# A change to a kernel

A Trainium2 kernel in Tile. Each change is traced through the code before it is run; then its result is given, and at the end why.

## The inputs

From the reference program:

~~~python
D_MODEL = 1024
BATCH = 1
SEQ = 1024
DEPTH = 1
DSA_PATTERNS = ((128, 1), (512, 4), (2048, 16))
DSA_GROUPS = 3
DSA_HEADS = 8
DSA_HEAD_DIM = 64
DSA_WIDTH = DSA_HEADS * DSA_HEAD_DIM
DSA_BLOCK = 128
ROPE_THETA = 10000.0
GDN_HEADS = 8
GDN_KEY_DIM = 64
GDN_VAL_DIM = 64
GDN_K_WIDTH = GDN_HEADS * GDN_KEY_DIM
GDN_V_WIDTH = GDN_HEADS * GDN_VAL_DIM
GDN_CONV = 4
GDN_CHUNK = 64
NORM_EPS = 1e-6
IN_SIZES = (
    DSA_GROUPS * 3 * DSA_WIDTH,
    DSA_WIDTH,
    2 * GDN_K_WIDTH + GDN_V_WIDTH,
    GDN_V_WIDTH,
    GDN_HEADS,
    GDN_HEADS,
    D_MODEL,
    D_MODEL,
)
IN_WIDTH = sum(IN_SIZES)
kernel_name = 'hybrid_dilated_attn_gated_deltanet_block'
_drawn_inputs = setup_inputs
def setup_inputs(seed: int = 0) -> dict:
    key = jax.random.key(seed)
    ks = jax.random.split(key, 12)
    f32 = jnp.float32
    x = jax.random.normal(ks[0], (BATCH, SEQ, D_MODEL), f32)
    norm_w = 1.0 + 0.05 * jax.random.normal(ks[1], (DEPTH, D_MODEL), f32)
    w_in = jax.random.normal(ks[2], (DEPTH, D_MODEL, IN_WIDTH), f32) * D_MODEL ** -0.5
    conv_w = jax.random.normal(ks[3], (DEPTH, GDN_CONV, 2 * GDN_K_WIDTH + GDN_V_WIDTH), f32) * GDN_CONV ** -0.5
    a_log = jnp.log(jax.random.uniform(ks[4], (DEPTH, GDN_HEADS), f32, 1.0, 16.0))
    dt_bias = 0.5 * jax.random.normal(ks[5], (DEPTH, GDN_HEADS), f32)
    gdn_norm_w = 1.0 + 0.05 * jax.random.normal(ks[6], (DEPTH, GDN_VAL_DIM), f32)
    w_up_a = jax.random.normal(ks[7], (DEPTH, DSA_WIDTH, D_MODEL), f32) * DSA_WIDTH ** -0.5
    w_up_b = jax.random.normal(ks[8], (DEPTH, GDN_V_WIDTH, D_MODEL), f32) * GDN_V_WIDTH ** -0.5
    w_out = jax.random.normal(ks[9], (DEPTH, D_MODEL, D_MODEL), f32) * D_MODEL ** -0.5
    final_norm_w = 1.0 + 0.05 * jax.random.normal(ks[10], (D_MODEL,), f32)
    return {'x': x, 'norm_w': norm_w, 'w_in': w_in, 'conv_w': conv_w, 'a_log': a_log,
            'dt_bias': dt_bias, 'gdn_norm_w': gdn_norm_w, 'w_up_a': w_up_a, 'w_up_b': w_up_b,
            'w_out': w_out, 'final_norm_w': final_norm_w}
def setup_inputs(seed=0):
    import zlib
    import numpy as np
    out = dict(_drawn_inputs(seed))
    spreads = {}
    factors = {'gdn_norm_w': 3.654}
    for name, (base, spread) in spreads.items():
        noise = np.random.default_rng([zlib.crc32(name.encode()), seed]).standard_normal(out[name].shape)
        drawn = base * np.exp(spread * noise) if base else spread * noise
        out[name] = jnp.asarray(drawn.astype(out[name].dtype))
    for name, factor in factors.items():
        out[name] = (out[name] * factor).astype(out[name].dtype)
    return out
~~~

## The kernel

This version passes the check below. Parts that the changes do not touch are left out, as marked.

~~~python
from contextlib import ExitStack
from itertools import zip_longest
import numpy as np
import concourse.bass as bass
import concourse.tile as tile
from concourse import mybir
from concourse._compat import with_exitstack
F32 = mybir.dt.float32
F16 = mybir.dt.float16
BF16 = mybir.dt.bfloat16
AF = mybir.ActivationFunctionType
ALU = mybir.AluOpType
AX = mybir.AxisListType
PSUM = bass.MemoryType.PSUM
S = 1024
# ... lines 16 to 18 left out
H_SCALE = 16.0
W_SCALE = 256.0
P_SCALE = 1.0 / (H_SCALE * W_SCALE)
# ... lines 22 to 25 left out
U_GATE = 28
def att_unit(g, hs, what):
    return U_ATT + (g * 2 + hs) * 3 + what
def gdn_unit(hb, what):
    return U_GDN + hb * 3 + what
RUNS = 32
RUNS7 = 28
SEVENS = ([att_unit(g, hs, w) for g in (1, 0) for hs in range(2) for w in range(2)]
          + [U_GATE + i for i in (0, 6, 7)] + [U_Z + i for i in range(4)])
SOLVE_LATER = 1500
SILU = ((1, 2), (0, 0), (1, 0))
ATT_LEAD = 4
ATT_PACE = (2, 2, 1)
ATT_PACE_LAST = (2, 1, 1)
V_LAG = 14
K_LAG = 4
Q_LAG = (14, 4)
Q_SUMS = (8, 3)
PACE = (4, 3)
UW_LAG = (12, (10, 4), 6)
STATE_LAG = 6
# ... lines 47 to 54 stand in the diff
GM_LAG = 2
BA_LAG = 8
PG_LAG = 20
PG_GAP = 6
WO_FIRST = 14
WO_LAG = 24
SIG_AHEAD = 2
PAIR_TICKS = 4
M_LAG = 12
@with_exitstack
def hybrid_block(ctx: ExitStack, tc: tile.TileContext, A):
    nc = tc.nc
    V, SC, PE, GP = nc.vector, nc.scalar, nc.tensor, nc.gpsimd
    def STT(out, in0, scalar, in1, op0, op1, eng=None):
        (eng or V).scalar_tensor_tensor(out, in0, scalar, in1, op0=op0, op1=op1)
    def TT(out, in0, in1, op, eng=None):
        (eng or V).tensor_tensor(out, in0, in1, op)
    ctx.enter_context(tc.manual_schedule(engines={nc.tensor.engine}))
    base = ctx.enter_context(tc.tile_pool(name="base", bufs=1))
    ps = ctx.enter_context(tc.tile_pool(name="ps", bufs=1, space=PSUM))
    def bank(tag, bufs):
        return ps.tile([128, 512], F32, name=f"ps_{tag}", tag=tag, bufs=bufs)
    start = [ctx.enter_context(ExitStack()) for _ in range(2)]
    wst = ctx.enter_context(tc.tile_pool(name="wst", bufs=1))
# ... lines 79 to 85 left out
    def load_xt(t, c):
        cs = slice(512 * c, 512 * c + 512)
# ... lines 88 to 99 left out
    ident = part(128)
    normw = part(KT)
    later = part(128)
# ... lines 103 to 121 left out
    V.tensor_scalar(nw16, normw, H_SCALE, None, op0=ALU.mult)
# ... lines 123 to 129 left out
    def load_w(src, c, n=256, eng=None):
        st = wst.tile([128, 4, n], F32, name="wstage", tag="wstage", bufs=2)
        (eng or nc.gpsimd).dma_start(out=st, in_=src[c])
# ... lines 133 to 135 left out
    def w_lo(st, hi, lo, c):
        STT(lo[:, 4 * c:4 * c + 4], st, W_SCALE, hi[:, 4 * c:4 * c + 4], ALU.mult, ALU.subtract)
    def w_tile(n):
        return wst.tile([128, KT, 256], F16, name=n, tag=n, bufs=2)
    def unit_tiles():
        return [w_tile(n) for n in ("whi", "wlo")]
    def mm3_steps(out, w, mov, ks=range(KT), first=True, last=True):
# ... lines 143 to 145 left out
        for i, k in enumerate(ks):
            PE.matmul(out, lhsT=wh(k), rhs=mh(k), start=first and i == 0, stop=False, skip_group_check=True)
            PE.matmul(out, lhsT=wh(k), rhs=ml(k), start=False, stop=False, skip_group_check=True)
            last_pe[0] = PE.matmul(out, lhsT=wl(k), rhs=mh(k), start=False, stop=last and i == len(ks) - 1,
# ... lines 150 to 154 left out
    def proj(w, ct, hf, out):
        hi, lo = w
        p = bank("mm", 3)
        cs, ts = slice(ct * 128, ct * 128 + 128), slice(hf * 512, hf * 512 + 512)
# ... lines 159 to 165 left out
    class Feed:
        def __init__(self):
            self.units, self.done, self.cur, self.late, self.now = [], set(), None, [], 0
        def add(self, name, src, gen):
            self.units.append((name, src, gen))
        def later(self, n, fn):
            self.late.append((self.now + n, fn))
        def ahead(self, i, left):
            if i < len(self.units):
                src = self.units[i][1]
                steps = [src.load] + [lambda n=n: src.split(n) for n in range(src.SPLITS)]
                busy = isinstance(self.units[i - 1][1], Seven)
                for at, fn in zip(src.AFTER_SEVEN if busy else src.AFTER, steps):
# ... lines 179 to 186 left out
        def step(self):
            if self.cur is None:
                if len(self.done) == len(self.units):
                    return False
                _, src, gen = self.units[len(self.done)]
                for n in range(src.SPLITS):
                    src.split(n)
                self.cur, self.left = gen(src.blocks), src.RUNS
# ... lines 195 to 220 left out
    class Normal:
        SPLITS, RUNS, AFTER, AFTER_SEVEN = 2, RUNS, (0, 8, 14), (1, 18, 21)
        def __init__(self, src):
            self.src, self.blocks, self.st, self.split_done = src, [], None, 0
        def load(self):
            if self.st is None:
                with tc.high_priority():
                    self.st = [load_w(self.src, c) for c in range(2)]
# ... lines 229 to 237 left out
    class Seven:
        SPLITS, RUNS, AFTER, AFTER_SEVEN = 4, RUNS7, (0, 20, 27), (1, 14, 20, 26)
        PAIRS = (("11", "11+21"), ("11+21+22", "12"), ("21+22", "22"), ("11+12+21+22",))
        def __init__(self, unit):
            self.src, self.blocks, self.part, self.split_done = A["w7"][SEVENS.index(unit)], [], {}, 0
        def load(self):
            if self.part:
                return
            with tc.high_priority():
                for n in range(2):
                    st = wst.tile([128, 4, 256], F32, name="wstage", tag="wstage", bufs=2)
                    st = st.rearrange("p a b -> p (a b)").rearrange("p (s n) -> p s n", n=512)
                    nc.gpsimd.dma_start(out=st, in_=self.src[n])
                    for j in range(2):
                        self.part["11 21 22 12".split()[2 * n + j]] = st[:, j]
        def split(self, n):
# ... lines 254 to 258 left out
            for b, name in enumerate(self.PAIRS[n]):
# ... lines 260 to 265 left out
                STT(t[:, b, 1], self.part[name], W_SCALE, t[:, b, 0], ALU.mult, ALU.subtract)
                self.blocks.append([t[:, b, x].rearrange("p (k c) -> p k c", c=128) for x in (0, 1)])
# ... lines 268 to 271 left out
    def by_token(g):
        def product(n, w, p, first):
            for i in range(4):
                def rows(x):
# ... lines 276 to 278 left out
                for _ in mm3_steps(p[:, 128 * i:128 * i + 128], [rows(x) for x in mov7[n]],
# ... lines 280 to 283 left out
    def seven_products(blocks, out, product=by_channel):
# ... lines 285 to 290 left out
        def copy(dst, src):
            with tc.high_priority():
                SC.copy(dst, src)
        y, rest = [], []
        def seed_y():
            y.append(bank("mm", 3))
            copy(y[0], x)
        def keep():
            rest.append(wst.tile([128, 512], F32, name="x7", tag="x7", bufs=1))
            copy(rest[0], q)
        yield from step(0, x, seed_y, True)
        yield from step(1, q, keep, True)
        yield from step(2, x, lambda: copy(q, x))
# ... lines 304 to 307 left out
    feed = Feed()
# ... lines 309 to 315 left out
    def add_squares(i, acc, c):
        eng = V
        for k in (4 * c, 4 * c + 2):
            dst = acc if k == 0 else sp.tile([128, 2, 256], F32, name="sq", tag="sq", bufs=2)
            SC.activation(dst, xs[i][:, k:k + 2], AF.Square)
            if k:
                TT(acc, acc, dst, ALU.add, eng)
        if c:
            TT(acc[:, 0], acc[:, 0], acc[:, 1], ALU.add, eng)
    def new_acc(i):
        return xt[:, i, 0:512].rearrange("p (a b) -> p a b", a=2)
    def rstd(i, acc):
        pr = bank("G", 2)
        for tt in range(2):
            PE.matmul(pr[:, tt:tt + 1], lhsT=acc[:, 0, tt * 128:tt * 128 + 128], rhs=ones[:, 0:1],
# ... lines 331 to 334 left out
        TT(diag, ident[:, None, :].to_broadcast([128, 2, 128]), r[:, :, None].to_broadcast([128, 2, 128]), ALU.mult)
    def spread(i):
        pb = bank("G", 2)
        PE.matmul(pb[:, :256], lhsT=ones, rhs=diag.rearrange("p a b -> p (a b)"), start=True, stop=True)
        return pb
    def scale_x(i, pb, c, eng=None):
        for k in range(4 * c, 4 * c + 4):
            x = xs[i][:, k]
            STT(x, x, nw16[:, k:k + 1], pb[:, :256], ALU.mult, ALU.mult, eng)
    def split_h(i, c, n=4):
        for k in range(4 * c, 4 * c + 4, n):
            x, hl = xs[i][:, k:k + n], [h[:, k:k + n, i * 256:i * 256 + 256] for h in (h_hi, h_lo)]
            SC.copy(hl[0], x)
            TT(hl[1], x, hl[0], ALU.subtract)
    def quarter(p, w, ct, i):
        cs, ts = slice(ct * 128, ct * 128 + 128), slice(i * 256, i * 256 + 256)
# ... lines 351 to 357 left out
        SC.activation(s0, s0, AF.Identity, bias=epsc, scale=1.0 / D)
        SC.activation(s1, s1, AF.Sqrt, bias=s0, scale=1.0 / D)
        V.reciprocal(s1, s1)
    def scale_rows(t):
        for c in range(2):
            x = xt[:, t, 512 * c:512 * c + 512]
            STT(x, x, ss[:, 2 * t + 1:2 * t + 2], nwr[c], ALU.mult, ALU.mult)
    def turn_rows(t):
        pts = [bank("G", 2), bank("G", 2)]
        for k in range(KT):
            PE.transpose(pts[k // 4][:, k % 4 * 128:k % 4 * 128 + 128], xt[:, t, 128 * k:128 * k + 128], ident)
        return pts
    def split_rows(t, pts, cs=(0, 1)):
        for c in cs:
            p = pts[c].rearrange("p (k n) -> p k n", k=4)
            hi, lo = [h[:, 4 * c:4 * c + 4, t * 128:t * 128 + 128] for h in (h_hi, h_lo)]
            SC.activation(hi, p, AF.Copy, scale=H_SCALE)
            STT(lo, p, H_SCALE, hi, ALU.mult, ALU.subtract)
    def rows_product(ps_, w, t, c):
        ts = slice(t * 128, t * 128 + 128)
        for a, b in ((0, h_hi), (0, h_lo), (1, h_hi)):
            for ct in range(2):
                for k in range(4 * c, 4 * c + 4):
                    PE.matmul(ps_[ct][:, ts], lhsT=w[a][:, k, ct * 128:ct * 128 + 128], rhs=b[:, k, ts],
                              start=(a == 0 and b is h_hi and t == 0 and k == 0), stop=(a == 1 and k == KT - 1),
                              skip_group_check=True)
    src = [A["w"][att_unit(2, 0, i)] for i in range(2)]
    w_first = [unit_tiles(), unit_tiles()]
    stage = [load_w(src[0], c, eng=nc.sync) for c in range(2)]
# ... lines 387 to 390 left out
    stage += [load_w(src[1], c, eng=nc.sync) for c in range(2)]
# ... lines 392 to 397 left out
    with tc.manual_schedule(engines={nc.vector.engine, nc.scalar.engine}):
        wq, wk = w_first
        q, k = qk
        TT(nwd, ident[:, None, :].to_broadcast([128, KT, 128]), normw[:, :, None].to_broadcast([128, KT, 128]), ALU.mult)
        nwr = [bank("mm", 3), bank("O", 1)]
        for c in range(2):
            PE.matmul(nwr[c], lhsT=ones0, rhs=nwd[:, 4 * c:4 * c + 4].rearrange("p a b -> p (a b)"), start=True, stop=True)
# ... lines 405 to 435 left out
        acc = [new_acc(0), new_acc(1)]
        for c in range(2):
            add_squares(2, acc[0], c)
        split_rows(3, pts)
        rows_product(k, wk, 0, 1)
        rstd(2, acc[0])
        for c in range(2):
            add_squares(3, acc[1], c)
# ... lines 444 to 449 left out
        rstd(3, acc[1])
# ... lines 451 to 461 left out
        V.tensor_copy(ident_b, ident)
# ... lines 463 to 468 left out
    oa_d = tc.dram_tile([4, 128, S], F32, name="oa_d")
    dram = {}
    for g in (1, 2):
        for hs in range(2):
            dram[g, hs] = tc.dram_tile([S, 264], F32, name=f"og{g}{hs}")
# ... lines 474 to 476 left out
    att = ctx.enter_context(ExitStack())
    ap = att.enter_context(tc.tile_pool(name="att", bufs=1, side="right"))
# ... lines 479 to 491 left out
    def rope_evict(g, x, p, ct, offset=None, rest=None):
        by = lambda y: y.rearrange("p (n r) -> p n r", r=DIL[g])
        x = x[:, ct].rearrange("p (r n) -> p n r", r=DIL[g])
        with tc.high_priority(offset=offset):
            if rest is None:
                SC.copy(x, by(p))
            else:
                STT(x, by(p), -1.0, by(rest), ALU.mult, ALU.subtract)
    def rope_half(g, pt, hf, x, offset=0):
        d = DIL[g]
        ts = slice(hf * 512, hf * 512 + 512)
        with tc.high_priority(offset=offset):
            cos, sin = [tabs[g][:, i:i + 1, ts].to_broadcast([128, 2, 512]) for i in range(2)]
# ... lines 505 to 507 left out
            TT(t[:, 0], t[:, 0], x[:, 1], ALU.subtract)
            TT(t[:, 1], t[:, 1], x[:, 0], ALU.add)
            nn = 512 // d
            src = t.rearrange("p a (r n) -> p a r n", r=d)
            dst = [pt[l].rearrange("p a (r n) -> p a r n", r=d)[:, :, :, hf * nn:hf * nn + nn] for l in "hl"]
            SC.copy(dst[0], src)
            TT(dst[1], src, dst[0], ALU.subtract)
    def rope_out(pt, pieces):
        with tc.high_priority():
            for name, dst, r0, _ in pieces:
                for hd in range(4):
                    nc.sync.dma_start(out=dst[r0:r0 + 32, hd], in_=pt[name[1]][32 * hd:32 * hd + 32, "AB".index(name[0])])
# ... lines 520 to 524 left out
    def rope_unit(g, tiles, what):
        def start():
            load_tabs(g)
            pt = rope_tiles()
            pieces = pieces_of(tiles(), what)
            x, n = {}, [0]
            def out(c, hf, p, rest=None):
# ... lines 532 to 535 left out
                if not first:
                    rope_half(g, pt, hf, x[hf])
                n[0] += 1
                if n[0] == 4:
                    rope_out(pt, pieces)
# ... lines 541 to 549 left out
    def rope_first(g, ws, pieces):
        pts = [rope_tiles(), {n: ap.tile([128, 2, S], F16, name=f"pk{n}", tag="V" + n, bufs=2) for n in "hl"}]
        def half(pt, banks, hf, *offset):
# ... lines 553 to 555 left out
            rope_half(g, pt, hf, x, *offset)
        for pt, banks in zip(pts, qk):
            half(pt, banks, 0, 0)
# ... lines 559 to 566 left out
        for pt, banks in zip(pts, ab):
            half(pt, banks, 1)
        for pt, pc in zip(pts, pieces):
            rope_out(pt, pc)
# ... lines 571 to 583 left out
    def v_unit(g, tiles):
# ... lines 585 to 588 left out
        def gen(w):
            wh, wl = w
            Vh, Vl = start()
            for jj in range(4):
                p = bank("mm", 3)
                for u in range(2):
                    j = 2 * jj + u
                    for i, _ in enumerate(mm3_steps(
                            p[:, u * 256:u * 256 + 256], (lambda k: tok(g, h_hi, k, j), lambda k: tok(g, h_lo, k, j)),
                            (lambda k: wh[:, k], lambda k: wl[:, k]), first=(u == 0))):
                        if u == 1 and i == KT - 1:
                            with tc.high_priority():
                                vh = Vh[:, 2 * jj:2 * jj + 2].rearrange("p a b -> p (a b)")
                                vl = Vl[:, 2 * jj:2 * jj + 2].rearrange("p a b -> p (a b)")
                                SC.activation(vh, p, AF.Copy, scale=H_SCALE * P_SCALE)
                                STT(vl, p, H_SCALE * P_SCALE, vh, ALU.mult, ALU.subtract)
                        if i % 2:
                            yield
        def gen7(w):
            vs = start()
            def out(c, hf, p, rest):
                cs = slice(128 * c, 128 * c + 128)
                vh, vl = [v[:, 4 * hf:4 * hf + 4, cs] if g == 0 else
                          v.rearrange("p (r h) c -> p r h c", h=2)[:, :, hf, cs] for v in vs]
                p = p.rearrange("p (i c) -> p i c", c=128)
                with tc.high_priority():
                    if rest is not None:
                        rest = rest.rearrange("p (i c) -> p i c", c=128)
                        x = rope_room()[:, 0].rearrange("p (i c) -> p i c", c=128)
                        STT(x, p, -1.0, rest, ALU.mult, ALU.subtract)
                        p = x
                    SC.activation(vh, p, AF.Copy, scale=H_SCALE * P_SCALE)
                    STT(vl, p, H_SCALE * P_SCALE, vh, ALU.mult, ALU.subtract)
            yield from seven_products(w, out, by_token(g))
        return gen, gen7
    cexp = 0.125 / (H_SCALE * H_SCALE)
# ... lines 625 to 631 stand in the diff
        else:
            new_osb = lambda j: ap.tile([128, 264], F32, name="osb", tag="osb", bufs=4)
        def blocks(j):
            if g == 2:
                return [j]
            first = j == 0 if g == 0 else j % 2 == 0
            return [j] if first else [j - 1, j]
        def scores(s):
            j, par = steps[s]
            kb = blocks(j)
            nk = len(kb)
            mask = amask[:, 256 - 128 * nk:256] if g < 2 else amask[:, 256:384]
            if par == 0:
                osbs[j] = new_osb(j)
            osb = osbs[j]
            psc = bank("S", 2)
            ks = slice(kb[0] * 128, kb[0] * 128 + 128 * nk)
            qs = slice(j * 128, j * 128 + 128)
            for u in range(2):
                hd = 2 * u + par
                out = psc[:, u * 256:u * 256 + 128 * nk]
                PE.matmul(out, lhsT=Qh[:, hd, qs], rhs=K[:, hd, ks], start=(u == 0), stop=False,
                          skip_group_check=True)
                PE.matmul(out, lhsT=Ql[:, hd, qs], rhs=K[:, hd, ks], start=False, stop=True,
                          skip_group_check=True)
            P = ap.tile([128, 2, 256], F32, name="sm", tag="sm", bufs=2)
            Ps[s] = P
            for u in range(2):
                hd = 2 * u + par
                with tc.high_priority():
                    V.tensor_tensor_reduce(P[:, u, :128 * nk], psc[:, u * 256:u * 256 + 128 * nk], mask,
                                           -cexp, -NEG, ALU.add, ALU.min, accum_out=osb[:, 256 + hd:257 + hd])
            for u in range(2):
                hd = 2 * u + par
                SC.activation(P[:, u, :128 * nk], P[:, u, :128 * nk], AF.Exp, bias=osb[:, 256 + hd:257 + hd],
                              scale=-1.0, accum_out=osb[:, 260 + hd:261 + hd])
        def turn(s):
            nk = len(blocks(steps[s][0]))
            P = Ps.pop(s)
            pt = bank("G", 2)
            for u in range(2):
                for i in range(nk):
                    c = (u * nk + i) * 128
                    PE.transpose(pt[:, c:c + 128], P[:, u, i * 128:i * 128 + 128], ident)
# ... lines 676 to 678 left out
            with tc.high_priority():
                SC.copy(th[:, :n], pt[:, :n])
                TT(tl[:, :n], pt[:, :n], th[:, :n], ALU.subtract)
            ths[s] = th, tl
        def values(s):
# ... lines 684 to 686 left out
            th, tl = ths.pop(s)
            if par == 0:
                pos[j] = bank("O", 1)
            po = pos[j]
            for u in range(2):
                hd = 2 * u + par
                out = po[:, hd * 64:hd * 64 + 64]
                vs = slice(hd * 64, hd * 64 + 64)
                for i, b in enumerate(kb):
                    c = slice((u * nk + i) * 128, (u * nk + i) * 128 + 128)
                    PE.matmul(out, lhsT=th[:, c], rhs=Vh[:, b, vs], start=(hd == 0 and i == 0), stop=False,
                              skip_group_check=True)
                    PE.matmul(out, lhsT=th[:, c], rhs=Vl[:, b, vs], start=False, stop=False,
                              skip_group_check=True)
                    PE.matmul(out, lhsT=tl[:, c], rhs=Vh[:, b, vs], start=False, stop=(i == nk - 1),
                              skip_group_check=True)
            if par == 0:
                return
            osb = osbs.pop(j)
            SC.copy(osb[:, :256], po[:, :256])
            if g == 1:
                dst = dram[g, hs].rearrange("(n r) c -> r n c", r=4)[j // 2, 128 * (j % 2):128 * (j % 2) + 128]
                nc.scalar.dma_start(out=dst, in_=osb)
# ... lines 710 to 716 stand in the diff
                scores(s)
                yield pace[0]
            if 0 <= s - 1 < n:
                turn(s - 1)
                yield pace[1] + (s >= n)
# ... lines 722 to 761 stand in the diff
    wide = base.tile([128, 512], F16, name="wide", tag="diag", bufs=1)
    wbas = wide[:, :256].rearrange("p (k c) -> p k c", c=32)
    later16 = wide[:, 256:384]
    gsplit = wide[:, 384:512].rearrange("p (l t b h) -> p l t b h", l=2, t=8, b=2)
    V.tensor_copy(later16, later)
    SC.activation(wbas[:, :, 0:16], wba, AF.Copy, scale=W_SCALE)
    STT(wbas[:, :, 16:32], wba, W_SCALE, wbas[:, :, 0:16], ALU.mult, ALU.subtract)
    sig = {}
    gsp = {}
    gpool = [rp, "gst", 1]
    def gate_unit(i, out):
        br, u = ("a", i) if i < 4 else ("b", i - 4)
        def gen7(w):
            def take(c, hf, p, rest):
                with tc.high_priority():
                    out(br, 2 * u + c, hf, p, rest)
            yield from seven_products(w, take)
        def gen(w):
            for c in range(2):
                for hf in range(2):
# ... lines 782 to 786 left out
    def gate_spill(br, dt, hf, p, rest=None):
# ... lines 788 to 790 left out
        if rest is not None:
            STT(t, p, -1.0, rest, ALU.mult, ALU.subtract)
            p = t
        SC.activation(t, p, AF.Tanh, scale=0.5 * P_SCALE)
# ... lines 795 to 800 left out
    def sums_of_h(k):
        x = {}
        for i in range(2):
            room = rp.tile([128, 2, 512], F32, name="hx", tag="rt" if i == 0 else "rx", bufs=1 + i)
            for j in range(2):
                x[i, j] = room[:, j]
                ts = slice(512 * j, 512 * j + 512)
                in_turn(V.tensor_tensor(x[i, j], h_hi[:, 4 * i + k, ts], h_lo[:, 4 * i + k, ts], ALU.add))
        TT(x[0, 0], x[0, 0], x[0, 1], ALU.subtract)
        TT(x[0, 1], x[1, 1], x[0, 1], ALU.subtract)
        STT(x[1, 1], x[1, 1], -1.0, x[0, 0], ALU.mult, ALU.subtract)
        STT(x[1, 0], x[1, 1], -1.0, x[1, 0], ALU.mult, ALU.subtract)
        for n, t in ((4, x[0, 0]), (1, x[0, 1]), (2, x[1, 1]), (5, x[1, 0])):
            hi, lo = [y[:, k] for y in sums[n]]
            SC.copy(hi, t)
            TT(lo, t, hi, ALU.subtract)
    sets = [(g, hs) for g in (2, 1, 0) for hs in range(2)]
    tiles = {}
# ... lines 819 to 831 left out
    def conv_unit(hb, what, dst_of, then=None):
        def gen(w):
            for c in range(2):
# ... lines 835 to 837 left out
                for hf in range(2):
                    def take(p):
                        with tc.high_priority():
# ... lines 841 to 845 left out
                            SC.copy(xc[:, 3:515], p)
                            a = pre[0].tile([128, 512], F32, name="ca", tag="ca", bufs=2)
                            SC.activation(a, p, AF.Copy, scale=cw[:, cidx, 3:4])
                            for j in (2, 1, 0):
                                STT(a, xc[:, j:j + 512], cw[:, cidx, j:j + 1], a, ALU.mult, ALU.add)
# ... lines 851 to 858 left out
                            else:
                                th = pre[0].tile([128, 512], F32, name="cth", tag="cth", bufs=1)
                                SC.activation(th, a, AF.Tanh)
                                for d, of in parts:
                                    STT(d, of(th), 1.0, of(a), ALU.add, ALU.mult)
                        last.append(xc)
# ... lines 865 to 875 left out
    for s, nxt in zip(sets, sets[1:]):
        if s == sets[0]:
            for k in range(4):
                feed.later(SUMS_AT[k], lambda k=k: sums_of_h(k))
# ... lines 880 to 893 left out
    pre.append(pp_)
    gpool[:] = pp_, "gst", 1
    def by_chunk(dst, x, hbs=(0, 1)):
        for hb in hbs:
            for b in range(2):
                r = slice(64 * b, 64 * b + 64)
# ... lines 900 to 902 left out
    for t in range(8):
        tk = slice(t * 128, t * 128 + 128)
        for k in range(KT):
            PE.matmul(pba[:, t * 32:t * 32 + 32], lhsT=h_hi[:, k, tk], rhs=wbas[:, k], start=(t == 0 and k == 0),
                      stop=False, skip_group_check=True)
            PE.matmul(pba[:, t * 32:t * 32 + 16], lhsT=h_lo[:, k, tk], rhs=wbas[:, k, 0:16], start=False,
# ... lines 909 to 912 left out
    STT(ba, pv[:, :, 0:16], P_SCALE, ba, ALU.mult, ALU.add)
# ... lines 914 to 917 left out
    V.tensor_scalar(beta, beta, 1.0, None, op0=ALU.add)
    V.reciprocal(beta, beta)
    TT(gg, ba[:, :, 8:16], dtb[:, None, :].to_broadcast([128, 8, 8]), ALU.add)
    STT(tmpa, gg, -1.0, gg, ALU.mult, ALU.max)
    SC.activation(tmpa, tmpa, AF.Exp, scale=-1.0)
    SC.activation(tmpa, tmpa, AF.Ln, bias=onec)
    STT(gg, gg, 0.0, tmpa, ALU.max, ALU.add)
    ea = pp_.tile([128, 8], F32, name="ea")
    SC.activation(ea, alog, AF.Exp)
    STT(gg, gg, -1.0, ea[:, None, :].to_broadcast([128, 8, 8]), ALU.mult, ALU.mult)
# ... lines 928 to 934 left out
    def over_chunks():
        pg = bank("G", 2)
        for h2 in range(2):
            PE.matmul(pg[64 * h2:64 * h2 + 64, 128:192], lhsT=ones[:, 0:64],
# ... lines 939 to 941 left out
        for b in range(2):
            PE.matmul(pg[64 * b:64 * b + 64, 192:256], lhsT=ident[:, 64 - 64 * b:128 - 64 * b], rhs=hi4,
                      start=False, stop=True, skip_group_check=True)
        SC.copy(hi4, pg[:, 192:256].rearrange("p (a t h) -> p a t h", a=2, t=8))
        feed.later(PG_GAP, lambda: in_chunks(pg))
    def in_chunks(pg):
        ggf = gg.rearrange("p t h -> p (t h)")
        PE.matmul(pg[:, 0:64], lhsT=upto, rhs=ggf, start=False, stop=True, skip_group_check=True)
        PE.matmul(pg[:, 64:128], lhsT=later, rhs=ggf, start=False, stop=True, skip_group_check=True)
# ... lines 951 to 954 left out
        for hb in range(2):
            src = gg[:, :, 4 * hb:4 * hb + 4].rearrange("p t (q e) -> p t e q", e=2)
            hi, lo = [gsplit[:, l, :, hb].rearrange("p t (e q) -> p t e q", e=2) for l in range(2)]
            V.tensor_copy(hi, src)
            TT(lo, src, hi, ALU.subtract)
    feed.later(PG_LAG, over_chunks)
# ... lines 961 to 967 left out
    gp = gctx.enter_context(tc.tile_pool(name="gdn", bufs=1, side="right"))
    p2_ = pctx.enter_context(tc.tile_pool(name="gpre2", bufs=1))
    def bc(x, n):
        return x[..., None].to_broadcast(list(x.shape) + [n])
    E, MT = [], []
    for hb in range(2):
        E.append(gp.tile([128, 8, 2, 2, 64], F32, name=f"E{hb}"))
        MT.append(gp.tile([128, 8, 2, 2, 64], F32, name=f"MT{hb}"))
# ... lines 976 to 991 left out
        SC.activation(ssum, ssum, AF.Sqrt, bias=epsc)
# ... lines 993 to 997 left out
    def decay(hb):
        for t in range(8):
# ... lines 1000 to 1006 left out
            TT(gm, bc(gsplit[:, :, t, hb], 64), upto64[:, None, None, :].to_broadcast([128, 2, 4, 64]), ALU.mult)
# ... lines 1008 to 1010 left out
            for l in range(2):
                PE.matmul(p[:, :256], lhsT=later16, rhs=gm[:, l].rearrange("p a i -> p (a i)"), start=(l == 0),
                          stop=False)
            PE.matmul(p[:, :256], lhsT=ident_b, rhs=hide_b[:, None, :].to_broadcast([128, 4, 64]),
# ... lines 1015 to 1020 left out
    def keep_keys(hb, t0, p):
        with tc.high_priority():
            SC.copy(key_rows(hb, t0 // 4)[:, t0 % 4:t0 % 4 + 2], p.rearrange("p (t h c) -> p t h c", t=2, c=64))
    def spill_keys(hb):
        hs = slice(4 * hb, 4 * hb + 4)
        for g in range(2):
            ts = slice(4 * g, 4 * g + 4)
            k = key_rows(hb, g)
            kd = p2_.tile([128, 4, 4, 64], F32, name="kd", tag="T1p", bufs=1)
            TT(kd, k, bc(eGl[:, ts, hs], 64), ALU.mult)
            nc.sync.dma_start(out=kd_d[ts, :, hs].rearrange("t p h c -> p t h c"), in_=kd)
            TT(k, k, bc(bgk[:, ts, hs], 64), ALU.mult)
            nc.sync.dma_start(out=kb_d[hb][:, ts], in_=k)
    def sumsq(hb, src, dst, take=None):
        for t0 in range(0, 8, 2):
            p = bank("S", 2)
            for t in (0, 1):
                for c in range(2):
                    o = (2 * t + c) * 128
                    PE.transpose(p[:, o:o + 128],
                                 src[2 * hb + c][:, 2 * (t0 + t):2 * (t0 + t) + 2].rearrange("p c i -> p (c i)"), ident)
# ... lines 1042 to 1047 left out
    def sumsq_steps(hb, src, dst):
        def step(t0):
            p = bank("O", 1)
            for t in (0, 1):
                for c in range(2):
                    o = (2 * t + c) * 128
                    PE.transpose(p[:, o:o + 128],
                                 src[2 * hb + c][:, 2 * (t0 + t):2 * (t0 + t) + 2].rearrange("p c i -> p (c i)"), ident)
# ... lines 1056 to 1058 left out
        for n in range(4):
            feed.later(Q_SUMS[hb] * n + 1, lambda n=n: step(2 * n))
    def pairs(hb, src, dst):
        for t0 in (0, 4):
            ps2 = [bank(n, 2) for n in ("GG", "SS")[(t0 // 4) ^ (src is not kT)]]
            for tt in range(4):
                for c in range(2):
                    for h2, c2 in ((0, 0), (1, 1), (0, 1), (1, 0)):
                        rows = slice(64 * h2, 64 * h2 + 64)
                        ch = 2 * (t0 + tt) + c2
                        o = (tt * 2 + c) * 64
                        PE.matmul(ps2[h2][64 * c2:64 * c2 + 64, o:o + 64], lhsT=kT[2 * hb + c][rows, ch],
                                  rhs=src[2 * hb + c][rows, ch], start=(tt == 0 and c == 0), stop=True,
# ... lines 1072 to 1077 left out
    def keys_side(hb):
        hsl = slice(4 * hb, 4 * hb + 4)
# ... lines 1080 to 1084 left out
        packs.append(pack[:, 0].rearrange("p t h -> p (t h)"))
# ... lines 1086 to 1096 left out
        PE.transpose(pp[0:64, 0:128], pack.rearrange("p a t h -> p (a t h)"), ident)
        packT = p2_.tile([64, 128], F32, name="packT", tag="packT", bufs=1)
        SC.copy(packT, pp[0:64, 0:128])
# ... lines 1100 to 1106 left out
    def solve(hb, m_d, bsc):
        As = p2_.tile([128, 32, 32], F32, name="As", tag="As", bufs=1)
        nc.sync.dma_start(out=As.rearrange("p j i -> p (j i)"), in_=m_d.rearrange("k n j i -> (k n) (j i)"))
        TT(As, As, bsc[:, 0, None, :].to_broadcast([128, 32, 32]), ALU.mult)
        TT(As, As, bsc[:, 1, :, None].to_broadcast([128, 32, 32]), ALU.mult)
# ... lines 1112 to 1114 left out
        for k in range(31):
# ... lines 1116 to 1118 left out
            TT(tv, As[:, k:k + 1, k + 1:].to_broadcast([128, k + 1, n]),
               X[:, :k + 1, k:k + 1].to_broadcast([128, k + 1, n]), ALU.mult)
            TT(X[:, :k + 1, k + 1:], X[:, :k + 1, k + 1:], tv, ALU.subtract)
        TT(X, X, bsc[:, 1, None, :].to_broadcast([128, 32, 32]), ALU.mult)
# ... lines 1123 to 1128 left out
        U = MT[hb]
# ... lines 1130 to 1138 left out
    def merge(hb, T1p, bsp):
        U = MT[hb]
        flat = U.rearrange("p t e q i -> p (t e q) i")
        def left(g):
            py = bank("S", 2)
            Y = p2_.tile([128, 16, 32], F32, name="Y", tag="rv", bufs=3)
            for n in range(16):
                for c2 in range(2):
                    r = 64 * c2
                    PE.matmul(py[r + 32:r + 64, n * 32:n * 32 + 32], lhsT=flat[r:r + 32, 16 * g + n, 32:64],
# ... lines 1149 to 1151 left out
            for c2 in range(2):
                r = slice(64 * c2 + 32, 64 * c2 + 64)
# ... lines 1154 to 1156 left out
        def right(g):
            pu, Y = bank("G", 2), Ys[g]
            for n in range(16):
                for c2 in range(2):
                    r = 64 * c2
                    PE.matmul(pu[r:r + 32, n * 32:n * 32 + 32], lhsT=Y[r + 32:r + 64, n],
                              rhs=flat[r + 32:r + 64, 16 * g + n, 32:64], start=(n == 0), stop=True,
                              skip_group_check=True)
                    yield
            for c2 in range(2):
                r = slice(64 * c2, 64 * c2 + 32)
                with tc.high_priority():
                    SC.copy(flat[r, 16 * g:16 * g + 16, 32:64], pu[r].rearrange("p (n i) -> p n i", i=32))
# ... lines 1170 to 1178 left out
    def state_parts(hb):
        def load(g):
            ts = slice(4 * g, 4 * g + 4)
# ... lines 1182 to 1189 left out
        for g in range(2):
            if g and not hb:
                loads.append(load(g))
                feed.tick(UW_LAG[0])
            rv, kb = loads[g]
            ts = slice(4 * g, 4 * g + 4)
            pu, pw = [[bank(n, 2), bank(n, 2)] for n in "GS"]
            for n in range(8):
                t, q, o = n // 2, n % 2, n * 64
                for x in range(2):
                    for r, e in ((0, 0), (1, 1), (0, 1), (1, 0)):
                        rs = slice(64 * r, 64 * r + 64)
                        Ub = MT[hb][rs, 4 * g + t, e, q]
                        if x == 0:
                            b = 64 * (r ^ e)
                            PE.matmul(pu[r][b:b + 64, o:o + 64], lhsT=Ub, rhs=rv[rs, t, 2 * q + e], start=(n == 0),
                                      stop=True, skip_group_check=True)
                        else:
                            b = 64 * e
                            PE.matmul(pw[r][b:b + 64, o:o + 64], lhsT=kb[rs, t, 2 * q + e], rhs=Ub, start=(n == 0),
                                      stop=True, skip_group_check=True)
            for x, ps2 in enumerate((pu, pw)):
                for r in range(2):
                    c2 = r ^ hb
                    uw = p2_.tile([128, 4, 2, 64], F32, name="uw", tag="rv", bufs=3)
                    with tc.high_priority():
                        (SC.copy if x else V.tensor_copy)(uw, ps2[r].rearrange("p (t q i) -> p t q i", q=2, i=64))
# ... lines 1217 to 1223 left out
    def values(hb):
        def then(c, vT):
            h0 = 4 * hb + 2 * c
            def turn(t0):
                p = bank("O", 1)
                for tt in range(4):
                    PE.transpose(p[:, tt * 128:tt * 128 + 128],
                                 vT[:, 2 * (t0 + tt):2 * (t0 + tt) + 2].rearrange("p c i -> p (c i)"), ident)
# ... lines 1232 to 1236 left out
            feed.later(V_LAG, lambda: turn(0))
            feed.later(V_LAG + V_GAP, lambda: turn(4))
# ... lines 1239 to 1247 left out
    for hb in range(2):
        decay(hb)
        side.append(keys_side(hb))
        with tc.high_priority(offset=-SOLVE_LATER):
            solved.append(solve(hb, *side[hb]))
# ... lines 1253 to 1264 left out
    def z_silu(out, p, rest):
        if rest is not None:
            STT(out, p, -1.0, rest, ALU.mult, ALU.subtract)
            p = out
        SC.activation(out, p, AF.Silu, scale=P_SCALE)
    def z_now(br, ct, hf, p, rest):
        ts = slice(hf * 512, hf * 512 + 512)
# ... lines 1272 to 1274 left out
        nc.sync.dma_start(out=oa, in_=oa_d[ct, :, ts])
        STT(gate, gate, H_SCALE, oa, ALU.mult, ALU.mult)
# ... lines 1277 to 1279 left out
        SC.copy(n[:, 0, ts], gate)
        TT(n[:, 1, ts], gate, n[:, 0, ts], ALU.subtract)
# ... lines 1282 to 1291 left out
    M_SCALE = 0.5 * P_SCALE * H_SCALE
# ... lines 1293 to 1310 left out
    def split_wo(kk):
        b11, b12, b21, b22 = wos[kk]
        def put(n, x):
            hi, lo = [y(kk) for y in wo7[n]]
            in_turn(SC.activation(hi, x, AF.Copy, scale=W_SCALE))
            STT(lo, x, W_SCALE, hi, ALU.mult, ALU.subtract)
        put(0, b11)
        in_turn(V.tensor_tensor(b11, b11, b12, ALU.subtract))
        put(4, b11)
        TT(b12, b22, b12, ALU.subtract)
        put(1, b12)
        put(6, b22)
        STT(b22, b22, -1.0, b11, ALU.mult, ALU.subtract)
        put(2, b22)
        put(3, b21)
        STT(b21, b22, -1.0, b21, ALU.mult, ALU.subtract)
# ... lines 1327 to 1329 left out
    def m_parts(k, hf):
# ... lines 1331 to 1335 left out
        def put(n, y):
            hi, lo = [m7[hf][n][:, l, kk].rearrange("p (a i) -> p a i", a=2) for l in range(2)]
            in_turn(SC.activation(hi, y, AF.Copy, scale=M_SCALE))
            STT(lo, y, M_SCALE, hi, ALU.mult, ALU.subtract)
# ... lines 1340 to 1356 left out
    def up_unit(u):
        def gen(w):
            wh, wl = w
            for c in range(2):
                dt = 2 * u + c
                cs = slice(c * 128, c * 128 + 128)
                load_sig(dt + SIG_AHEAD)
                if c == 0 and u < 3:
                    feed.later(WO_LAG, lambda: split_wo(u + 1))
                for hf in range(2):
                    ts = slice(hf * 512, hf * 512 + 512)
                    for bi, br in enumerate("ab"):
                        p = bank("S", 2) if bi == 0 else bank("mm", 3)
                        for i, _ in enumerate(mm3_steps(
# ... lines 1371 to 1373 left out
                            if i == 3:
                                with tc.high_priority():
                                    STT(sig[br, dt][:, ts], sig[br, dt][:, ts], 1.0, p, ALU.add, ALU.mult)
# ... lines 1377 to 1411 left out
    late.append(fp)
# ... lines 1413 to 1417 left out
    late.append(fpb)
    oss = gs.tile([128, 8, 8], F32, name="oss")
    def hv(x):
        return x.rearrange("p (h v) -> p h v", v=64)
    def rows(b):
        return slice(64 * b, 64 * b + 64)
    order = [(hb, j) for j in range(4) for hb in range(2)]
    for t in range(8):
# ... lines 1426 to 1430 left out
        at = cp.tile([128, 2, 2, 2, 64], F32, name="at", tag="at", bufs=2)
# ... lines 1432 to 1444 left out
        for c2 in range(2):
            ch = 2 * t + c2
            ov = ob[:, t, 4 * c2:4 * c2 + 4]
            if ch:
                pwq = [bank("S", 2), bank("S", 2)]
                for i in range(2):
                    for q in range(2):
                        for e, hb in ((0, 0), (1, 1), (0, 1), (1, 0)):
                            b, c, o = c2 ^ hb, 2 * hb + q, (2 * i + q) * 64
                            src = qt[rows(e), c, b] if i else wt[rows(e), c2, c]
# ... lines 1455 to 1548 left out
    m7.append([late[1].tile([128, 2, S], F16, name=f"mb{n}", tag=f"osa{n}" if n < 4 else "oTb",
# ... lines 1550 to 1558 left out
        def add(self, p, cs, sign=1.0):
# ... lines 1560 to 1669 left out
def _constants():
    f = np.float32
    p = np.arange(128)
    same = (p[:, None] // 64) == (p[None, :] // 64)
    i64 = np.arange(64)
    cols = [
# ... lines 1676 to 1698 left out
        for hs in range(2):
# ... lines 1700 to 1718 left out
def _layout(x, norm_w, w_in, conv_w, a_log, dt_bias, gdn_norm_w, w_up_a, w_up_b, w_out, final_norm_w):
# ... lines 1720 to 1722 left out
    rows = lambda v: np.broadcast_to(np.asarray(v).reshape(1, -1), (128, np.asarray(v).size))
# ... lines 1724 to 1762 left out
~~~

## The check

Each version is built for the chip and then run in the instruction-level simulator with its race detector on. The run must end, and the outputs must be finite and agree with the reference within bounds. A version can fail by a data race, a semaphore race, a deadlock, NaN or inf, wrong values, a read of memory that it has not written, or a refusal by the build. The simulator fills memory that was never written with NaN and refuses most reads of bytes that still belong to an earlier tile. Tile gives a tile its slot at its first write; tiles of one tag take their slots in the order in which the code first writes them, while other ready work may be reordered; a deadlock over slots is found when the kernel is built.

## Change 1, to the kernel above

~~~diff
--- before.py
+++ after.py
@@ -47,8 +47,8 @@
 OB_LAG = 12
 ZS = 1
 SCAN_LEAD = 6
-OG = 2
-TURN_LAG = 20
+OG = 1
+TURN_LAG = 28
 SUMS_AT = (4, 36, 68, 100)
 MERGE_TICKS = 5
 V_GAP = 8
@@ -625,7 +625,7 @@
     def att_run(g, hs, ts, pace):
         Qh, Ql, K, Vh, Vl = ts
         steps = [(j, par) for j in range(8) for par in range(2)]
-        osbs, Ps, ths, pos = {}, {}, {}, {}
+        osbs, Ps, ths, pos, both = {}, {}, {}, {}, []
         if (g, hs) == sets[-1]:
             room = ap.tile([128, 2048], F32, name="osbs", tag="Ks", bufs=2)
             new_osb = lambda j: room[:, j % 7 * 264:j % 7 * 264 + 264]
@@ -710,7 +710,9 @@
             elif g == 2:
                 nc.scalar.dma_start(out=dram[g, hs].rearrange("(n r) c -> r n c", r=8)[j], in_=osb)
             else:
-                feed.later(TURN_LAG, combine(hs, j, osb))
+                both.append(osb)
+                if j % 2:
+                    feed.later(TURN_LAG, combine(hs, j - 1, both[-2:]))
         n = len(steps)
         for s in range(n + 2):
             if s < n:
@@ -722,40 +724,47 @@
             if 0 <= s - 2 < n:
                 values(s - 2)
                 yield pace[2] + 2 * (s > n)
-    def combine(hs, j, osb):
-        rows = slice(j * 128, j * 128 + 128)
-        og = ap.tile([128, 2, 264], F32, name="og", tag="og", bufs=OG)
+    def combine(hs, j, both):
+        rows = slice(j * 128, j * 128 + 256)
+        og = ap.tile([128, 2, 2, 264], F32, name="og", tag="og", bufs=OG)
         for i, g in enumerate((1, 2)):
-            nc.sync.dma_start(out=og[:, i], in_=dram[g, hs][rows])
-        md = ap.tile([128, 3, 8], F32, name="md", tag="md", bufs=2)
-        V.tensor_copy(md[:, 0], osb[:, 256:264])
-        V.tensor_copy(md[:, 1:3], og[:, :, 256:264])
-        sml = ap.tile([128, 3, 4], F32, name="sml", tag="sml", bufs=2)
-        f = ap.tile([128, 3, 4], F32, name="f", tag="f", bufs=2)
-        mx = ap.tile([128, 3, 4], F32, name="mx", tag="mx", bufs=2)
-        TT(mx[:, 0], md[:, 0, :4], md[:, 1, :4], ALU.min)
-        TT(mx[:, 0], mx[:, 0], md[:, 2, :4], ALU.min)
-        TT(sml, md[:, :, :4], mx[:, 0:1].to_broadcast([128, 3, 4]), ALU.subtract)
+            nc.sync.dma_start(out=og[:, :, i], in_=dram[g, hs][rows].rearrange("(j p) c -> p j c", p=128))
+        md = ap.tile([128, 3, 2, 8], F32, name="md", tag="md", bufs=1)
+        for i in range(2):
+            V.tensor_copy(md[:, 0, i], both[i][:, 256:264])
+        V.tensor_copy(md[:, 1:3], og[:, :, :, 256:264].rearrange("p j g c -> p g j c"))
+        sml = ap.tile([128, 3, 2, 4], F32, name="sml", tag="sml", bufs=1)
+        f = ap.tile([128, 3, 2, 4], F32, name="f", tag="f", bufs=2)
+        mx = ap.tile([128, 3, 2, 4], F32, name="mx", tag="mx", bufs=2)
+        flat = lambda x: x.rearrange("p g j h -> p g (j h)")
+        of_all = lambda x: x.rearrange("p j h -> p (j h)")[:, None, :].to_broadcast([128, 3, 8])
+        TT(mx[:, 0], md[:, 0, :, :4], md[:, 1, :, :4], ALU.min)
+        TT(mx[:, 0], mx[:, 0], md[:, 2, :, :4], ALU.min)
+        TT(sml, md[:, :, :, :4], mx[:, 0:1].to_broadcast([128, 3, 2, 4]), ALU.subtract)
         SC.activation(f, sml, AF.Exp, scale=-1.0)
-        TT(sml, f, md[:, :, 4:8], ALU.mult)
+        TT(sml, f, md[:, :, :, 4:8], ALU.mult)
         TT(mx[:, 1], sml[:, 0], sml[:, 1], ALU.add)
         TT(mx[:, 1], mx[:, 1], sml[:, 2], ALU.add)
         V.reciprocal(mx[:, 2], mx[:, 1])
-        STT(f, f, 1.0 / H_SCALE, mx[:, 2:3].to_broadcast([128, 3, 4]), ALU.mult, ALU.mult)
-        def hv(x):
-            return x.rearrange("p (h v) -> p h v", v=64)
-        for i, src in ((1, og[:, 0, :256]), (2, og[:, 1, :256]), (0, osb[:, :256])):
-            TT(hv(src), hv(src), f[:, i, :, None].to_broadcast([128, 4, 64]), ALU.mult)
-        acc = osb[:, :256]
-        TT(acc, acc, og[:, 0, :256], ALU.add)
-        TT(acc, acc, og[:, 1, :256], ALU.add)
+        STT(flat(f), flat(f), 1.0 / H_SCALE, of_all(mx[:, 2]), ALU.mult, ALU.mult)
+        for i in range(2):
+            acc = both[i][:, :256].rearrange("p (h v) -> p h v", v=64)
+            TT(acc, acc, f[:, 0, i, :, None].to_broadcast([128, 4, 64]), ALU.mult)
+            for g in range(2):
+                for h in range(4):
+                    STT(acc[:, h], og[:, i, g, 64 * h:64 * h + 64], f[:, 1 + g, i, h:h + 1], acc[:, h], ALU.mult, ALU.add)
         def turn_out():
             pt = bank("G", 2)
-            for c in range(2):
-                PE.transpose(pt[:, c * 128:c * 128 + 128], acc[:, c * 128:c * 128 + 128], ident)
-            SC.copy(acc, pt[:, :256])
-            nc.scalar.dma_start(out=oa_d[2 * hs:2 * hs + 2, :, rows].rearrange("c p i -> p c i"),
-                                in_=acc.rearrange("p (c i) -> p c i", c=2))
+            for i in range(2):
+                for c in range(2):
+                    o = (2 * i + c) * 128
+                    PE.transpose(pt[:, o:o + 128], both[i][:, c * 128:c * 128 + 128], ident)
+            for i in range(2):
+                out = both[i][:, :256]
+                SC.copy(out, pt[:, 256 * i:256 * i + 256])
+                cols = slice(rows.start + 128 * i, rows.start + 128 * i + 128)
+                nc.scalar.dma_start(out=oa_d[2 * hs:2 * hs + 2, :, cols].rearrange("c p i -> p c i"),
+                                    in_=out.rearrange("p (c i) -> p c i", c=2))
         return turn_out
     wba = wst.tile([128, 4, 256], F32, name="wba", tag="wstage", bufs=2)[:, 0, :128].rearrange("p (k c) -> p k c", c=16)
     nc.gpsimd.dma_start(out=wba, in_=A["w_ba"])
~~~

### Trace

**Step 1. Hunks in order.**
- Constants: `OG` goes 2 → 1 and `TURN_LAG` 20 → 28.
- `att_run`: adds a list `both`.
- g == 0 branch: appends each `osb`, and only at odd j calls `combine(hs, j - 1, both[-2:])`, whose `turn_out` goes to `feed.later(TURN_LAG, ...)`.
- `combine`: covers 256 rows. `og` becomes [128,2,2,264], `md` [128,3,2,8] and `sml` [128,3,2,4], the last two with one buffer each. `f` and `mx` double in size.
- Weighting: the multiplies of `og` and the adds become STT with a [128,1] scalar per head.
- `turn_out`: four transposes into one "G" bank, two copies back into the osbs, two DMAs to `oa_d`.

**Step 2. Shapes of the new loads and maths.**
`rows = slice(j * 128, j * 128 + 256)` with j = 0, 2, 4, 6 covers 0..1023, the last being 768..1023. `rearrange("(j p) c -> p j c", p=128)` gives [128,2,264], and `og[:, :, i]` is [128,2,264] with partitions in dim 0. The md copy reads `og[:, :, :, 256:264]` permuted to p g j c, [128,2,2,8], matching `md[:, 1:3]`. `flat(f)` is [128,3,8], and `of_all(mx[:, 2])` is 8 values broadcast over 3. In both, the j,h order is the same. The scalar `f[:, 1 + g, i, h:h + 1]` is [128,1] and weights og's g index 0 (group 1) with f[1] and index 1 (group 2) with f[2]. The arithmetic is the old sum: osb·f0 + og0·f1 + og1·f2.

**Step 3. Are all bytes written before they are read?**
`md[:, 0, i]` is written for i = 0, 1 from the two osbs, and `md[:, 1:3]` from og. mx[:, 0], [:, 1] and [:, 2] are each written whole before use. Each osb's columns 256:264 come from the two par passes' `accum_out`, and 0:256 from `SC.copy(osb[:, :256], po[:, :256])`, which precedes the append. Nothing is left as NaN here.

**Step 4. Space and banks.**
`og` held 2 buffers × 2·264·4 = 4224 bytes and now holds 1 × 4224, so it shrinks. `md` stays at 192 bytes in all (2 × 96 against 1 × 192), and `sml` at 96. `f` and `mx` each grow from 96 to 192 bytes before padding, which is small. In `turn_out`, o takes 0, 128, 256 and 384, so the output ends at column 512: exactly one 2 KiB bank, the per-matmul limit stated in the Trainium skill's "PSUM — Partial Sum Buffer". Transposes overwrite disjoint columns, so clearing bits between them harms nothing.

**Step 5. og with a single buffer.**
Can og of pair (2,3) wait on something later on PE? The last readers of og are the STTs into `acc[:, h]`, emitted in `combine` itself; `turn_out` reads only `both`. Those vector operations need DMA data and the osbs, both earlier. The single slot is released without help from `turn_out`.

**Step 6. How long does each osb now live?**
Set (0,1) is `sets[-1]` and uses `room`, with places j % 7. Set (0,0) takes the else branch: `ap.tile([128, 264], F32, name="osb", tag="osb", bufs=4)`. There osb 4 needs the slot of osb 0. The last accesses of osb 0 are in `turn_out`: the transposes of `both[i]`, `SC.copy(out, ...)` and the DMA from it. Is `turn_out` emitted before anything on PE that needs osb 4?

**Step 7. The old count for (0,0).**
`combine` for j = 0 ran in values(1), at s = 3. With pace (2,2,1), its remaining yield gives 1 tick, and s = 4..7 give 20, so `later(20)` falls due by the end of s = 7. `scores(8)`, where osb 4 begins, is emitted at s = 8. The old lag thus freed osb 0 just ahead of its reuse. With the faster pace (2,1,1) there are 1 + 16 = 17 ticks before scores(8), and 1 + 20 + 2 = 23 before turn(8), which still admits 20. Which pace (0,0) receives lies in lines left out.

**Step 8. The new count.**
The first pair is combined at odd j = 1: values(3), at s = 5. Until scores(8) is emitted, the ticks are 1 + 5 + 5 = 11 with pace (2,2,1). Until turn(8), emitted in s = 9 after scores(9), they are 1 + 3·5 + 2 = 18 with pace (2,2,1), or 1 + 3·4 + 2 = 15 with (2,1,1). `turn_out` is due at 28, which is s = 11 with the slower pace. So it is emitted after scores(8), scores(9) and turn(8).

**Step 9. Does the late emission merely delay, or close a circle?**
PE is under `tc.manual_schedule(engines={nc.tensor.engine})`, so its instructions keep code order. turn(8) on PE executes `PE.transpose(pt[:, c:c + 128], P[:, u, ...], ident)` and needs P of step 8. That P is produced by an instruction with `accum_out=osb[:, 256 + hd:257 + hd]` on osb 4, then by an Exp whose bias is osb 4. osb 4's first write needs a slot. The four slots hold osbs 0..3, and the earliest of (0,0)'s to be given back is osb 0 or 1, both held by pair (0,1)'s `turn_out`; osbs 2 and 3 wait for an even later one. That `turn_out` begins with transposes queued on PE behind turn(8). The circle is: turn(8) → P 8 → osb 4 → osb 0's release → turn_out's transposes → turn(8). High priority on the vector operation cannot help, as the slot itself is missing.

**Step 10. Could the unit of ticks rescue it?**
The code that turns `yield pace[...]` into ticks is left out. To bring `turn_out` ahead of turn(8), three and a half steps would have to yield 28 ticks, about eight per step, against printed paces of 4 or 5. The 4-slot reuse agreeing with lag 20 in step 7 supports reading one pace unit as one tick.

**Step 11. Set (0,1).**
With `room`, osb 7 overwrites place 0 at scores(14). At pace 4, 28 ticks after s = 5 end in s = 12, ahead of scores(14). Place 0 is the only place reused, so this set has room for the longer lag. The four-slot set does not.

**Step 12. Weighing.**
Arithmetic, bytes, banks and the single og slot all close. The osb lifetime in set (0,0) does not: a pair's turn held back 28 ticks keeps slots that the fixed PE order needs earlier, on every schedule. The forecast is a deadlock over the "osb" slots, found at the build. The remaining doubt is the unseen tick accounting.

Verdict before the run: it deadlocks (chance of passing: 8 in 100).

### Result

The version deadlocked.

~~~text
DeadlockException: Deadlock detected!
Tile og_6136 (needed by I-6137, InstDMACopy from kernel.py::731) is waiting for a slot of tag 'og' (without tag= or offset=, a tile's tag is its name) of pool 'att' (bufs=1); all of that tag's slots are held by og_5791.
Tile osb_5642 (needed by I-5649, InstCustomDveAnt from kernel.py::662) is waiting for a slot of tag 'osb' (without tag= or offset=, a tile's tag is its name) of pool 'att' (bufs=4); all of that tag's slots are held by osb_5171, osb_5222, osb_5341, osb_5513.
Tile wstage_6025 (needed by I-6026, InstDMACopy from kernel.py::132) is waiting for a slot of tag 'wstage' (without tag= or offset=, a tile's tag is its name) of pool 'wst' (bufs=2); all of that tag's slots are held by wstage_5730, wstage_5732.
If the tiles on a line above must be live at the same time, raise bufs= for their tag or give some of them another tag.
  line 1768, in kernel: with tile.TileContext(nc) as tc:
~~~

## Trying a fix

Step 9 found this circle. osb_5642 is osb 4 of set (0,0), and the four held slots are osbs 0 to 3. og_5791, numbered after osb_5642, fits pair (2,3): its combine needs values(7), queued on PE behind turn(8). TURN_LAG = 28 is the fault.

~~~diff
--- before.py
+++ after.py
@@ -49,5 +49,5 @@
 SCAN_LEAD = 6
 OG = 1
-TURN_LAG = 28
+TURN_LAG = 10
 SUMS_AT = (4, 36, 68, 100)
 MERGE_TICKS = 5
~~~

From the combine at s = 5, turn(8) comes at least 15 ticks later, so a lag of 10 puts the transposes ahead of it, and osb 0 and 1 return for osbs 4 and 5. Later pairs repeat every four steps. The combine waits only for values(3), its loads and earlier vector work, so the earlier transposes should close no new circle. No space is added. Left-out tick code and a fault hidden behind the build's refusal remain the risks. Chance of passing: 85 in 100.

The patched version passed the check.

The pass confirms that the build finds no deadlock once the lag is 10; the patched version was not run on a chip. It does not show which pace set (0,0) gets, since 10 is below both counts. The patch cures the fault and keeps the pairing. It gives up the longer delay between `combine` and its transposes. `bufs=6` for `osb` is another place to mend, if pool `att` has 2112 bytes more per partition. That was not run; by the count, osb 6 would then be the first to need osb 0's slot, and turn(12) comes at least 31 ticks after the combine, beyond a lag of 28.

## Why change 1 failed

The rule is that PE keeps code order under `manual_schedule(engines={nc.tensor.engine})`, and a slot is freed only after its tile's last access, so `turn_out` has to be emitted before turn(8). The rule comes from the code and the slot behaviour. Before the change, the lag of 20 ran from values(1), with at least 23 ticks left before turn(8). The pairing moves the start to values(3), which leaves fewer ticks before turn(8). The fault is thus the lag together with the later start, not the rise to 28 alone.

On a chip. The build stops while the instructions are being ordered, so no program exists and nothing reaches a chip.

The trace in hindsight. Steps 8 and 9 decided it, and the first line to read in the message is the `osb` one.

Step 4 is false in "so it shrinks": `og` was 2 × 2112 = 4224 bytes and is now 1 × 4224, unchanged.

Steps 7, 8 and 10 rested on left-out lines for the pace of (0,0) and for one pace unit being one tick. The deadlock settles that the release came too late.

To carry over. When work is batched over pairs and its release is delayed by a lag, recount from the later start of the batch: whatever the release of the oldest tile waits for on the fixed-order engine must be emitted ahead of the first instruction on that engine that waits, directly or through other engines, for that slot again.
